# A change to a kernel

A Trainium2 kernel in raw Bass. Each change is traced through the code before it is run; then its result is given, and at the end why.

## The inputs

From the reference program:

~~~python
D_MODEL = 1024
BATCH = 1
SEQ = 512
DEPTH = 2
N_MIXERS = 3
ROPE_THETA = 500000.0
NORM_EPS = 1e-6
BLOCK = 128
NEG_INF = -1e30
SWA_HEADS = 16
SWA_KV_HEADS = 4
SWA_HEAD_DIM = D_MODEL // SWA_HEADS
SWA_GROUP = SWA_HEADS // SWA_KV_HEADS
SWA_WINDOW = 128
SWA_ROT = SWA_HEAD_DIM // 4
RWKV_HEAD_DIM = 64
RWKV_HEADS = D_MODEL // RWKV_HEAD_DIM
RWKV_DECAY_LORA = 64
RWKV_A_LORA = 64
RWKV_GATE_LORA = 160
RWKV_GN_EPS = 64e-5
MLA_HEADS = 16
MLA_NOPE = 64
MLA_ROPE = 32
MLA_V = 64
MLA_Q_LORA = 384
MLA_KV_LORA = 256
FFN_DIM = 2816
CONV_WIDTH = 3
F32 = jnp.float32
DEPTH_2 = 1
N_MEM = 256
A_HEADS = 4
A_HEAD_DIM = 64
A_V_DIM = 2 * A_HEAD_DIM
B_GROUPS = ((128, 1), (512, 4), (2048, 16))
B_HEADS_PER_GROUP = 4
B_HEAD_DIM = 128
C_HEADS = 4
C_HEAD_DIM = 128
N_BRANCHES = 3
BRANCH_WIDTH = 512
D_FF = -(-8 * D_MODEL // (3 * 256)) * 256
Q_BLOCK = 128
EPS = 1e-6
ALIBI_MAX_BIAS = 8.0
A_QK_COLS = A_HEADS * 2 * A_HEAD_DIM
A_V_COLS = A_HEADS * A_V_DIM
D_IN = sum(IN_SIZES)
def setup_inputs(seed=0):
    out = dict(first_inputs(seed))
    for name, value in second_inputs(seed + 1).items():
        if name != "x":
            out[name + "_2"] = value
    return out
def setup_inputs(seed=0):
    import zlib
    import numpy as np
    out = dict(_drawn_inputs(seed))
    spreads = {}
    factors = {'swa_q_gain': 6.419,
     'swa_k_gain': 5.587,
     'swa_sinks': 8.0,
     'rwkv_w1': 4.434,
     'rwkv_w2': 4.402,
     'rwkv_lnx_b': 7.229,
     'norm_mix_2': 4.928,
     'b_gate_2': 8.0,
     'a_q_norm_2': 8.0,
     'a_k_norm_2': 8.0,
     'a_lambda_q2_2': 44.368,
     'a_lambda_k2_2': 200.0,
     'a_subln_2': 29.43,
     'b_q_norm_2': 8.0,
     'b_k_norm_2': 8.0,
     'mem_norm_2': 8.0,
     'c_q_norm_2': 8.0,
     'c_k_norm_2': 8.0,
     'norm_ffn_2': 5.373}
    for name, (base, spread) in spreads.items():
        noise = np.random.default_rng([zlib.crc32(name.encode()), seed]).standard_normal(out[name].shape)
        drawn = base * np.exp(spread * noise) if base else spread * noise
        out[name] = __import__('jax').numpy.asarray(drawn.astype(out[name].dtype))
    for name, factor in factors.items():
        out[name] = (out[name] * factor).astype(out[name].dtype)
    return out
~~~

## The kernel

This version passes the check below. Parts that the changes do not touch are left out, as marked.

~~~python
import math
from contextlib import ExitStack
import numpy as np
import concourse.bass as bass
from concourse import mybir
F32 = mybir.dt.float32
F32R = mybir.dt.float32r
ALU = mybir.AluOpType
ACT = mybir.ActivationFunctionType
AX = mybir.AxisListType
P = 128
T = 512
D = 1024
KT = D // P
TT = T // P
FFN = 2816
FT = FFN // P
N_MEM = 256
# ... lines 19 to 23 left out
C = 64
# ... lines 25 to 78 left out
    before, upto = [], []
# ... lines 80 to 83 left out
    after = [np.where(half_ == q, i > t, i < t) for q in range(2)]
# ... lines 85 to 103 left out
CONST_SIZE = [sum(CONST_W[n] for n in s) for s in CONST_SETS]
# ... lines 105 to 110 left out
    def inc(self, ins, name):
        assert self.names[self.n % len(self.names)] == name, (name, self.names[self.n % len(self.names)])
        ins.then_inc(self.sem, 1)
        self.n += 1
    def wait(self, eng, j, name):
        eng.wait_ge(self.sem, j * len(self.names) + self.index[name] + 1)
# ... lines 117 to 119 left out
def build(nc, ctx, x_in, mem_in, w_in, vec_in, row_in, const_in, small_in, x_spill, out):
# ... lines 121 to 134 left out
    def at(off, *dims):
        n = int(np.prod(dims))
        assert off + n <= TOTAL, off + n
        v = arena[:, off:off + n]
        if len(dims) == 1:
            return v
        if len(dims) == 2:
            return v.rearrange("p (a b) -> p a b", a=dims[0])
        return v.rearrange("p (a b c) -> p a b c", a=dims[0], b=dims[1])
# ... lines 144 to 166 left out
        off = 0
# ... lines 168 to 172 left out
    def kview(buf, which, name):
        o, w = const(which, name)
        return buf[:, o:o + w]
    ident, ones, blk = (kview(kc, 0, n) for n in ("ident", "ones", "blk"))
# ... lines 177 to 179 left out
    banks = ctx.enter_context(nc.psum_tensor("banks", [P, 8 * 512], F32))
# ... lines 181 to 192 left out
    off = 0
# ... lines 194 to 197 left out
        for _, n in cut(kts):
# ... lines 199 to 216 left out
    def split_high(act, w):
# ... lines 218 to 223 left out
        act.activation(wsplit[w % SPLITS][0][:, 0:n], ring[w % RING][:, 0:n], ACT.Copy).then_inc(w_high, 1)
# ... lines 225 to 236 left out
    def unit_list():
        out_ = []
        def add(ph, **k):
# ... lines 240 to 266 left out
    NBUF = 8
# ... lines 268 to 270 left out
    M = Mem()
    M.nsq = at(NORM, 2, 512)
    M.nacc, M.nrs = at(NORM + 1024, 512), at(NORM + 1536, 512)
    o = BASE + 2 * KT * T
    M.score = at(o, NBUF, 512); o += NBUF * 512
    M.pts = at(o, 2, 512); o += 1024
    M.sq = at(o, 2, 512); o += 1024
    M.rs = at(o, 2, 512); o += 1024
    M.stmp = at(o, 2, 512); o += 1024
    M.qn = at(o, 2, 512); o += 1024
    M.t1 = at(o, 2, 512); o += 1024
    M.q = at(o, KT, T); o += KT * T
    M.k = at(o, 4, T); o += 4 * T
    M.v = at(o, TT, 256); o += TT * 256
    M.o = at(o, TT, D); o += TT * D
    kp_swa = at(o, CONST_SIZE[1]); o += CONST_SIZE[1]
    assert o <= NORM, o
    F = Mem()
    o = BASE + 2 * KT * T
    F.hid = pair(o, FT, T); o += 2 * FT * T
    F.sg = at(o, 2, 512); o += 1024
    F.stmp = at(o, 2, 512); o += 1024
    assert o <= NORM, o
    F.acc = at(NORM, 4, 512)
# ... lines 295 to 379 left out
    OUT_BANK = {"swa_o": 2, "a_o": 5, "b_o": 2, "c_o": 2}
# ... lines 381 to 400 left out
    def act_split(act, name, i, src, dst):
# ... lines 402 to 404 left out
        act.activation(dst[0], src((s0 + i) % 2), ACT.Copy).then_inc(act_high, 1)
    def dve_split(dve, name, i, src, dst):
        s0 = SG[name][0]
        dve.wait_ge(act_high, s0 + i + 1)
        dve.tensor_tensor(dst[1], src((s0 + i) % 2), dst[0].bitcast(F32), ALU.subtract).then_inc(act_low, 1)
# ... lines 410 to 422 left out
    R = Mem()
    R.k = at(XAT, KT, T)
    R.h = at(o, KT, T); R.xx = at(o + KT * T, KT, T)
    o += 2 * KT * T
    R.r = at(o, KT, T); o += KT * T
    R.v = at(o, TT, D); o += TT * D
    R.w1h = at(o, T); o += T
    R.a1h = at(o, T); o += T
    R.g1h = at(o, 2, T); o += 2 * T
    R.xv = [pair(o, KT, T), pair(o + 2 * KT * T, KT, T)]
    o += 4 * KT * T
    R.stmp = at(o, 2, T); o += 2 * T
    R.vt = at(o, T); o += T
    assert o <= TOTAL, o
    o = BASE
    R.w2 = [at(o + 2 * P * i, 2, P) for i in range(2)]
    o += 4 * P
    kp_rw = at(o, CONST_SIZE[2]); o += CONST_SIZE[2]
# ... lines 441 to 443 left out
    o = BASE + 4 * KT * T + 4 * T
    CORE = o
    R.AR, R.BK = [], []
    for i in range(2):
        R.AR.append([at(o + 1024 * d, NC, 2, C) for d in range(2)]); o += 2048
# ... lines 449 to 457 stand in the diff
    R.X = at(o, 2, C); o += P
    R.SA = at(o, 2, C); o += P
    R.S = at(o, 2, C); o += P
    R.SF = at(o, 2, C); o += P
    R.bp, R.zt = at(o, T), at(o + T, T); o += 2 * T
    R.F = [at(o + 16 * i, 2, NC) for i in range(2)]; o += 32
    R.E, R.cc, R.dd = at(o, 2, NC), at(o + 16, 2, NC), at(o + 32, 2, NC); o += 48
    R.bon = [at(o + 8 * i, 8) for i in range(2)]; o += 16
    R.m8, R.v8 = at(o, 8), at(o + 8, 8); o += 16
    assert o <= TOTAL, o
    R.g2 = at(CORE, 2, D)
    R.z = pair(CORE + 2 * D, KT, T)
    R.ztmp = at(CORE + 2 * D + 2 * KT * T, 2, T)
# ... lines 471 to 475 left out
    VARIANTS = [("rw_v", 3), ("rw_w1", 1), ("rw_r", 0), ("rw_a1", 4), ("rw_k", 2), ("rw_g1", 5)]
    N_KP = 2
    PRE_PE = ["ss", "sw0", "sa0", "sw1", "sa1"]
    PRE_ACT = ["ksq", "rn", "sw0", "sa0", "sw1", "sa1", "er0", "ea0", "ei0", "er1", "ea1", "ei1", "F"]
    PRE_DVE = ["mx", "kkn", "G0", "G1", "AR0", "AR1"]
# ... lines 481 to 493 stand in the diff
                 ("bonus_pe", BON_PE), ("bonus_dve", BON_DVE),
                 ("post_pe", POST_PE), ("post_act", POST_ACT), ("post_dve", POST_DVE),
                 ("inv_pe", INV_PE), ("inv_act", INV_ACT), ("inv_dve", INV_DVE), ("inv_pool", INV_POOL),
# ... lines 497 to 503 stand in the diff
        ch = c if d == 0 else TT - 1 - c
        return d, ch, 2 * ch + p
    w2_full = [sem(f"w2_full{i}") for i in range(2)]
    xx_ready = sem("xx_ready")
    def pe_rwkv(pe, tile, turn_values):
        for i, (name, _) in enumerate(VARIANTS):
            for k, t in enumerate(tiles_of[name]):
                def turn_last():
                    if name == "rw_v" and k:
                        turn_values("rw_v", k - 1, R.vt)
                    elif i == 1:
# ... lines 515 to 518 left out
        rp, ra, rd, rg, bp, bd, op, oa, od, p2, a2, d2, g2, pc, ac, dc, gc = steps()
        def ss(j, bank):
            ra.wait(pe, j, "ksq")
            rp.inc(pe.matmul(bank, blk, rn, start=True, stop=True), "ss")
        def lora(j, n, bank):
            d = int(n[2])
            src, i = (R.w1h, 0) if n[:2] == "sw" else (R.a1h, 1)
            pe.wait_ge(w2_full[j % 2], 16 * (j // 2 + 1))
            rp.inc(pe.matmul(bank, R.w2[j % 2][hf(d), i, :], src[hf(d), :], start=True, stop=True), n)
        def bonus(j, bank):
            bd.wait(pe, j, "rkk")
            for t in range(TT):
                mm = pe.matmul(bank[:, 2 * t:2 * t + 2], bprod[:, t * P:(t + 1) * P], half, start=True, stop=True)
            bp.inc(mm, "sum")
        def turn_y(j, n, bank):
            od.wait(pe, j, "bp" if n == "bt" else "yn")
            for t in range(TT):
                src = R.bp[:, t * P:(t + 1) * P] if n == "bt" else R.Y[j % 2][0][:, t, :, :].rearrange("p a b -> p (a b)")
                mm = pe.transpose(bank[:, t * P:(t + 1) * P], src, ident)
            op.inc(mm, n)
        def aux(i, q):
            j, slot = i // TT, 2 * (i % TT) + q
            bank = PP[1]
            if slot == 0 and j + 1 < KT:
                ss(j + 1, bank)
            elif 1 <= slot <= 4 and j + 1 < KT:
                lora(j + 1, PRE_PE[slot], bank)
            elif slot == 5:
                bonus(j, bank)
            elif slot >= 6 and j:
                turn_y(j - 1, POST_PE[slot - 6], bank)
        def aux_left(i, q):
# ... lines 551 to 555 left out
            elif slot == 5:
                bd.wait(pe, j, "bon")
            elif slot == 6 and j:
                oa.wait(pe, j - 1, "zt")
            elif slot == 7 and j:
                od.wait(pe, j - 1, "z")
        def scores(i):
            j, c = i // TT, i % TT
            AR, BK = R.AR[j % 2], R.BK[j % 2]
            if c == 0:
# ... lines 566 to 581 stand in the diff
                        d, ch, n = lane(c, q, p)
                        for h in range(2):
# ... lines 584 to 659 stand in the diff
                                   start=True, stop=True)
            pc.inc(mm, "SA")
            for h in range(2):
# ... lines 663 to 680 stand in the diff
                                   start=False, stop=True)
                if last and h == 0:
                    pc.inc(mm, "S")
            pc.inc(mm, "Y")
        eye = kview(kp_rw, 2, "eye64")
        ss(0, psum[0])
        for b, n in enumerate(PRE_PE[1:]):
            lora(0, n, psum[1 + b])
        for i in range(ITERS + 1):
            off, seq = i < ITERS, i > 0
# ... lines 691 to 734 stand in the diff
        pe.wait_ge(kp_full, 16 * N_KP)
        for j in range(KT):
            if j >= 2:
                pe.wait_ge(z_ready, j - 1)
            pe.matmul(psum[2 + j % 2][:, :], R.g2[:, 0, j * P:(j + 1) * P], R.g1h[:, 0, :], start=True, stop=False)
            pe.matmul(psum[2 + j % 2][:, :], R.g2[0:32, 1, j * P:(j + 1) * P], R.g1h[0:32, 1, :], start=False, stop=True) \
              .then_inc(sem("g_done"), 1)
    def act_rwkv(act, link, copy_tiles):
# ... lines 743 to 752 left out
        for i, (name, _) in enumerate(VARIANTS):
# ... lines 754 to 764 left out
        rp, ra, rd, rg, bp, bd, op, oa, od, p2, a2, d2, g2, pc, ac, dc, gc = steps()
        def ksq(j):
            if j:
                rd.wait(act, j - 1, "AR1")
            ra.inc(act.activation(rn, R.k[:, j, :], ACT.Square, scale=vcol("k_k", j)), "ksq")
# ... lines 770 to 782 left out
        def factor(j, n):
            if n == "F":
                ra.inc(act.activation(R.F[j % 2], R.E, ACT.Exp, bias=ZB, scale=-KAPPA), n)
                return
            d = int(n[2])
            inc, exc = G[d], sw[d]
            s = -KAPPA if d == 0 else KAPPA
            rd.wait(act, j, f"G{d}")
            if n[:2] == "er":
                i = act.activation(er[d], inc if d == 0 else exc, ACT.Exp, bias=ZB, scale=s)
            elif n[:2] == "ea":
                i = act.activation(ea[d], exc if d == 0 else inc, ACT.Exp, bias=ZB, scale=s)
            else:
                i = act.activation(ei[d], inc if d == 0 else exc, ACT.Exp, bias=ZB, scale=-s)
            ra.inc(i, n)
# ... lines 798 to 801 left out
        def shifted_bonus(j, bank):
# ... lines 803 to 805 left out
            oa.inc(act.activation(R.zt, bank, ACT.Identity, bias=vcol("lnx_b", j)), "zt")
        ksq(0)
        act.preload_act_table_set("natural_log_exp_and_others")
        norm_k(0)
        for b, n in enumerate(PRE_PE[1:]):
            sigmoid(0, n, psum[1 + b])
        for n in PRE_ACT[6:]:
            factor(0, n)
        for i in range(ITERS + 1):
# ... lines 815 to 826 stand in the diff
                for p in range(2):
# ... lines 828 to 883 stand in the diff
                outputs(1)
        rstd(KT - 1)
        shifted_bonus(KT - 1, psum[2])
        barrier(act, "gate")
        for j in range(KT):
            act_split(act, "z", j, lambda p: R.ztmp[:, p, :], R.z[j])
    def pool_rwkv(pool, advance):
# ... lines 891 to 900 left out
        for name, _ in VARIANTS:
# ... lines 902 to 908 left out
        pool.dma_start(kp_rw, const_in[:, sum(CONST_SIZE[:2]):sum(CONST_SIZE[:3])]).then_inc(kp_full, 16)
        pool.wait_ge(kp_full, 16)
        barrier(pool, "core")
        rp, ra, rd, rg, bp, bd, op, oa, od, p2, a2, d2, g2, pc, ac, dc, gc = steps()
        eye = kview(kp_rw, 2, "eye64")
# ... lines 914 to 930 left out
        def keep_state(it, q):
            j, c, st = it // TT, it % TT, 2 * it + q
            if st:
                dc.wait(pool, st - 1, "S")
            else:
                rd.wait(pool, 0, "mx")
            if c == 0 and q == 0:
                ra.wait(pool, j, "F")
# ... lines 939 to 946 left out
        for i in range(ITERS + 1):
            off, seq = i < ITERS, i > 0
            j, c = i // TT, i % TT
            more = j + 1 < KT
            if seq:
                keep_state(i - 1, 0)
            if off:
# ... lines 954 to 963 stand in the diff
                    k_a(j + 1, 0)
                if c == 2 and more:
                    k_a(j + 1, 1)
                if c == 3 and more:
                    b_k(j + 1, 0)
            if seq:
                keep_state(i - 1, 1)
            if off and c == 3 and more:
                b_k(j + 1, 1)
        barrier(pool, "gate")
        pool.dma_start(R.g2, small_in[:, 2 * D:4 * D].rearrange("p (a b) -> p a b", a=2)).then_inc(kp_full, 16)
    def dve_rwkv(dve, link, move_values):
# ... lines 976 to 984 left out
        for i, (name, mu) in enumerate(VARIANTS):
            for kt in range(KT):
# ... lines 987 to 992 left out
                dve.scalar_tensor_tensor(R.stmp[:, (SG["xv"][0] + n_) % 2, :], R.xx[:, kt, :], vcol("mu", 8 * mu + kt), h[:, kt, :],
                                         ALU.mult, ALU.add).then_inc(xv_ready, 1)
# ... lines 995 to 1001 left out
        barrier(dve, "core")
        rp, ra, rd, rg, bp, bd, op, oa, od, p2, a2, d2, g2, pc, ac, dc, gc = steps()
        lanes = kview(kp_rw, 2, "lane_mask").rearrange("p (q b) -> p q b", q=2)
        diag = kview(kp_rw, 2, "diag").rearrange("p (q b) -> p q b", q=2)
# ... lines 1006 to 1011 stand in the diff
            rp.wait(dve, j, "ss")
            rd.inc(dve.tensor_scalar(rn, bank, 1e-24, None, ALU.max), "mx")
        def kk(j):
            ra.wait(dve, j, "rn")
# ... lines 1016 to 1018 left out
        def decay_sums(j, d):
            ra.wait(dve, j, f"sw{d}")
            rd.wait(dve, j, "kkn")
            if j:
                rg.wait(dve, j - 1, "BK1")
                ra.wait(dve, j - 1, "F")
# ... lines 1025 to 1054 left out
        def y_mean(j):
            ac.wait(dve, 2 * (TT * j + TT - 1) + 1, "Y")
# ... lines 1057 to 1086 left out
        def spread(i, slot):
            j, c = i // TT, i % TT
            more, prev = j + 1 < KT, j > 0
# ... lines 1090 to 1131 left out
            elif at_ == (3, "U3") and prev:
                y_normed(j - 1)
            elif at_ == (3, "U4") and more:
                a_(j + 1, 1)
            elif at_ == (3, "U5") and prev:
                y_out(j - 1, PP[1])
            elif at_ == (3, "U6") and more:
                r_(j + 1, 1)
        for i in range(ITERS + 1):
# ... lines 1141 to 1155 stand in the diff
                gc.wait(dve, st, "SF")
                if c_ == TT - 1 and q == 1:
                    dc.inc(dve.memset(R.S, 0.0), "S")
                    return
                pc.wait(dve, st, "S")
                for d in range(2):
                    n = lane(c_, q, d ^ q)[2]
                    s_ = dve.scalar_tensor_tensor(R.S[:, d, :], PP[d][:, P:P + C], R.F[it // TT % 2][:, d, n:n + 1], R.SF[:, d, :],
                                                  ALU.mult, ALU.add)
# ... lines 1165 to 1201 stand in the diff
        y_average(KT - 1)
        y_centre(KT - 1)
        y_square(KT - 1)
        y_var(KT - 1)
        y_normed(KT - 1)
# ... lines 1207 to 1218 left out
    def _(sp):
# ... lines 1220 to 1233 left out
    def _(pe):
        def tile(t, rhs, gate=None, mid=None):
            wait_bank(pe, t)
            for p, (b0, n) in zip(pieces_of[t], cut(kts_of[t])):
                pe.wait_ge(w_low, p + 1)
                hi, lo = wsplit[p % SPLITS]
                for b in range(n):
# ... lines 1241 to 1248 left out
                    mm = pe.matmul(dst, lo[:, c], x[0], start=False, stop=kt == kts_of[t] - 1)
                    if b == n - 1:
                        mm.then_inc(piece_done, 1)
# ... lines 1252 to 1269 left out
        def turn_values(name, f, src):
# ... lines 1271 to 1277 left out
            for q in range(src.shape[-1] // P):
                mm = pe.transpose(psum[6 + v % 2][:, q * P:(q + 1) * P], src[:, q * P:(q + 1) * P], ident)
            mm.then_inc(v_turned, 1)
        def project(names, rhs, gate=None):
            seq = [(name, f, t, N_MEM if name in ("c_k", "c_v") else T) for name in names
                   for f, t in enumerate(tiles_of[name])]
            def small(i):
                if 1 <= i <= len(seq):
                    name, f, _, width = seq[i - 1]
# ... lines 1287 to 1301 left out
        def attend(ph):
            us = units[ph]
            L = LAG[ph]
            A = att(ph)
            def scores(U):
# ... lines 1307 to 1311 left out
                if ph == "swa":
                    a = 64 * (h % 2)
                    lhs, rhs = M.q[a:a + 64, h // 2, qs], M.k[a:a + 64, h // 4, ks]
                elif ph == "a":
                    lhs, rhs = B.aq[64 * c:64 * c + 64, h, qs], B.ak[64 * c:64 * c + 64, h, ks]
                elif ph == "c":
                    lhs, rhs = B.cq[:, h, qs], B.ck[:, h, ks]
                else:
                    lhs, rhs = B.bq[:, g, qs], B.bk[:, g, ks]
                pe.matmul(psum[2 + u % 3][:, 0:U["n"] * P], lhs, rhs, start=True, stop=True).then_inc(AT_S, 1)
            def turn(U):
# ... lines 1323 to 1326 left out
                for b in range(U["n"]):
                    mm = pe.transpose(psum[5 + u % 2][:, b * P:(b + 1) * P], A.score[:, u % NBUF, b * P:(b + 1) * P], ident)
                mm.then_inc(AT_PT, 1)
            def pv(U):
# ... lines 1331 to 1334 left out
                for b in range(U["n"]):
# ... lines 1336 to 1344 left out
                    mm = pe.matmul(psum[7][:, 0:v.shape[-1]], A.pts[:, u % 2, b * P:(b + 1) * P], v,
                                   start=U["first"] and b == 0, stop=U["last"] and b == U["n"] - 1)
                mm.then_inc(AT_V, 1)
            last = {"swa": "swa_k", "a": "a_k", "c": "c_q"}.get(ph, f"b_k{ph[-1]}")
            pe.wait_ge(HN_OUT if ph == "swa" else HN_Q, hn[last] + len(tiles_of[last]))
# ... lines 1350 to 1359 left out
        def turn_out(name, src, n, after=None):
            for f in range(n):
# ... lines 1362 to 1366 left out
                for q in range(TT):
                    mm = pe.transpose(psum[OUT_BANK[name] + f % 2][:, q * P:(q + 1) * P], src(f, q), ident)
                mm.then_inc(turned, 1)
# ... lines 1370 to 1373 left out
        def ffn(L):
            name = ("ch0", "ch1", "ffn")[L]
            fm(f"up{L}", h_split, gate=lambda kt: wait_split(pe, name, kt))
            fm(f"down{L}", lambda kt: F.hid[kt], gate=lambda kt: wait_split(pe, f"hid{L}", kt))
# ... lines 1378 to 1425 left out
    def _(act):
# ... lines 1427 to 1430 left out
        def hn_tiles(name, n, group, width=T, src=None):
            h0 = hn[name]
            s = att(name)
            for i in range(n):
                H = h0 + i
                if src is None:
                    t = tiles_of[name][i]
                    wait_tile(act, t)
                    bank = bank_of(t)
                else:
                    bank = src(i)
                if H >= 2:
                    act.wait_ge(HN_ST, H - 1)
                act.activation(s.sq[:, H % 2, 0:width], bank[:, 0:width], ACT.Square).then_inc(HN_SQ, 1)
# ... lines 1445 to 1452 left out
        def copy_tiles(name, dst, func=ACT.Copy, only=None, buffers=2):
# ... lines 1454 to 1464 left out
        def square(name, j, src, width=T):
            n = NORMS.index(name)
            i = KT * n + j
            if n and name != "mem":
                act.wait_ge(x_ready, NXB[name] + j + 1)
            if i >= 2:
                act.wait_ge(N_ACC, i - 1)
            act.activation(M.nsq[:, i % 2, 0:width], src[:, j, :], ACT.Square).then_inc(N_SQ, 1)
# ... lines 1473 to 1492 left out
        def attend(ph):
            us = units[ph]
            L = LAG[ph]
# ... lines 1496 to 1529 left out
        def ffn(L):
            if L < 2:
                for n, t in enumerate(tiles_of[f"up{L}"]):
# ... lines 1533 to 1542 left out
                    if g:
# ... lines 1544 to 1547 left out
                        act.activation(F.sg[:, m % 2, :], F.acc[:, (44 * L + 2 * i) % 4, :], ACT.Silu).then_inc(sem("silu"), 1)
                        if i:
                            act_split(act, f"hid{L}", i - 1, lambda p: F.stmp[:, p, :], F.hid[i - 1])
            else:
                for n, t in enumerate(tiles_of["up2"]):
                    i = n // 2
                    advance(t)
                    if n % 2 == 0:
# ... lines 1556 to 1558 left out
                        act.activation(F.sg[:, i % 2, :], bank_of(t)[:, :], ACT.Silu).then_inc(glu_gate, 1)
# ... lines 1560 to 1593 left out
        def values(name, width=T):
            h = {"b_v1": "b0", "b_v2": "b1", "b_v3": "b2", "c_v": "b3"}.get(name)
            if h:
                act.wait_ge(AT_V, units[h][-1]["u"] + 1)
            copy_tiles(name, lambda k: (B.pts[:, (VT[name][0] + k) % 2, 0:width], P))
# ... lines 1599 to 1651 left out
    def _(pool):
        link = linker(pool, pool_chain)
        def add_square(name, j, width=T):
# ... lines 1655 to 1663 left out
            else:
                pool.wait_ge(N_ACC, i)
                pool.tensor_tensor(a, a, s, ALU.add).then_inc(N_ACC, 1)
# ... lines 1667 to 1727 left out
    def _(dve):
        link = linker(dve, dve_chain)
        def norm(name, src=xT, dst=None, tmp=None, width=T):
# ... lines 1731 to 1743 left out
        def hn_tiles(name, n, gain, dst, rope=False, width=T, src=None, after=None):
            h0 = hn[name]
            s = att(name)
            def rotate(i):
# ... lines 1748 to 1754 left out
                dve.tensor_tensor(d, d, tw, ALU.add).then_inc(HN_OUT, 1)
# ... lines 1756 to 1772 left out
        def move_values(name, dst, only=None):
# ... lines 1774 to 1783 left out
        def add_x(name):
            for k, t in enumerate(tiles_of[name]):
                wait_tile(dve, t)
                dve.tensor_tensor(xT[:, k, :], bank_of(t)[:, :], xT[:, k, :], ALU.add).then_inc(x_ready, 1)
        def attend(ph):
            us = units[ph]
            L = LAG[ph]
# ... lines 1791 to 1793 left out
            for s in range(len(us) + L + 2):
                r = s - L - 2
                if 0 <= r < len(us) and us[r]["last"]:
# ... lines 1797 to 1805 left out
                    elif ph == "a":
# ... lines 1807 to 1809 left out
                        else:
                            link(dve.tensor_tensor(ri, ri, lam, ALU.mult))
                            dve.wait_ge(AT_D, U["G"])
                            dve.scalar_tensor_tensor(B.O4[:, qb, h * P:(h + 1) * P], psum[7][:, 0:P], ri, B.tA,
                                                     ALU.mult, ALU.add).then_inc(AT_D, 1)
# ... lines 1815 to 1822 left out
                if s < len(us):
# ... lines 1824 to 1828 left out
                    if ph == "c":
                        dve.tensor_reduce(mx, bank, AX.X, ALU.max).then_inc(AT_M, 1)
                    else:
# ... lines 1832 to 1839 left out
                        dve.tensor_tensor_reduce(out=A.score[:, u % NBUF, 0:w], in0=bank, in1=bias, scale=1.0,
                                                 scalar=3 * NEG, op0=ALU.add, op1=ALU.max, accum_out=mx).then_inc(AT_M, 1)
                    if U["last"]:
# ... lines 1843 to 1848 left out
                        else:
                            a = (u - 2) % 12
                            dve.tensor_reduce(nm, mxc[:, a:a + 3], AX.X, ALU.max, negate=True).then_inc(AT_N, 1)
        def ffn(L):
# ... lines 1853 to 1855 left out
            for i in range(FT):
                tmp = F.stmp[:, (SG[f"hid{L}"][0] + i) % 2, :]
                dve_free(dve, f"hid{L}", i)
                if L < 2:
                    for g in range(2):
# ... lines 1861 to 1865 left out
                        dve.scalar_tensor_tensor(a[:, 0:T - 1], b[:, 1:T], vcol("conv_w", L * 132 + 88 + g * FT + i),
                                                 a[:, 0:T - 1], ALU.mult, ALU.add).then_inc(conv_done, 1)
# ... lines 1868 to 2018 left out
    col = lambda v: np.asarray(v).reshape(-1, P).T
    two = lambda v: np.concatenate([v, v])[:, None]
# ... lines 2021 to 2055 left out
~~~

## The check

Each version is built for the chip and then run in the instruction-level simulator with its race detector on. The run must end, and the outputs must be finite and agree with the reference within bounds. A version can fail by a data race, a semaphore race, a deadlock, NaN or inf, wrong values, a read of memory that it has not written, or a refusal by the build. The simulator fills memory that was never written with NaN and refuses most reads of bytes that still belong to an earlier tile. The race detector takes semaphore waits and drains, with what follows from them, as order. Queue order serves between TensorE's matmuls and transposes, except in the row-tile case below; on another engine it does not order a compute instruction's write after an earlier compute instruction's read, whatever the distance. It also counts as data races, when nothing orders them, two engines on one PSUM bank and 32-partition quadrant, reads included; two matmuls from different row tiles of one tiling mode into one bank and quadrant; and two Pool instructions in which different Q7 cores both read or both write the same 16 partitions, the cores being counted from each operand's start partition. A wait on an engine's compute instruction covers its earlier compute instructions. Most reads of SBUF or PSUM bytes last written under another tensor's name are refused, padding included.

## Change 1, to the kernel above

~~~diff
--- before.py
+++ after.py
@@ -449,9 +449,11 @@
         R.BK.append([[at(o + 1024 * d + 512 * i_, T) for i_ in range(2)] for d in range(2)]); o += 2048
     R.Y = [[at(o + 1024 * i + 512 * d, TT, 2, C) for d in range(2)] for i in range(2)]; o += 2048
     R.AM = [at(o + 768 * i, 2, 2, 3 * C) for i in range(2)]; o += 2 * 768
-    R.TK = [at(o + 768 * i, 2, 384) for i in range(2)]; o += 2 * 768
+    R.TK = [at(o + 512 * i, 2, 256) for i in range(2)]; o += 1024
     R.U = [at(o + 256 * i, 2, 2, C) for i in range(2)]; o += 512
     R.D = at(o, 2, 2, C); o += 256
+    R.DF = at(o, 2, C); o += P
+    R.E2, R.E4 = at(o, 2, C), at(o + P, 2, C); o += 2 * P
     R.NM = at(o, 2, 3, P); o += 768
     R.P2 = at(o, 2, 2, P); o += 512
     R.P4 = at(o, 2, 2, P); o += 512
@@ -481,13 +483,11 @@
     PRE_POOL = ["kd0", "kd1", "BK0", "BK1", "kds"]
     BON_PE, BON_DVE = ["sum"], ["rkk", "bon"]
     POST_PE, POST_ACT, POST_DVE = ["bt", "yt"], ["rstd", "zt"], ["bp", "ysum", "var", "yn", "z"]
-    two = lambda *s: [f"{n}_{h}" for n in s for h in range(2)]
-    INV_PE = ["NT", "A"] + two("S1") + ["S2_0", "U2_0", "S2_1", "U2_1", "S3_0", "U3_0", "S3_1", "U3_1"] + \
-        two("T", "U4", "Q1", "U5", "Q2", "U6")
-    INV_ACT = two("S1", "S2", "S3", "T", "Q1", "Q2")
-    INV_DVE = two("DT", "D", "M", "U2", "U3", "U4", "U5", "U6")
-    INV_POOL = two("U1")
-    SEQ_PE, SEQ_ACT, SEQ_DVE, SEQ_POOL = ["R", "SA", "S", "Y"], ["SA", "Y"], ["X", "S"], ["SF"]
+    INV_PE = ["NT", "A", "S1", "S2", "U2", "S3", "U3", "T", "U4", "Q1", "U5", "Q2", "U6"]
+    INV_ACT = ["S1", "S2", "U2", "S3", "U3", "T", "U4", "Q1", "Q2"]
+    INV_DVE = ["NM", "DF", "D", "M", "S1", "S2", "U2", "S3", "U3", "U4", "Q1", "U5", "Q2", "U6"]
+    INV_POOL = ["U1", "E2", "E4"]
+    SEQ_PE, SEQ_ACT, SEQ_DVE, SEQ_POOL = ["V", "R", "SA", "S", "Y"], ["X", "SA", "Y"], ["S"], ["SF"]
     def steps():
         return [Steps(sem("core_" + n), l) for n, l in
                 (("pre_pe", PRE_PE), ("pre_act", PRE_ACT), ("pre_dve", PRE_DVE), ("pre_pool", PRE_POOL),
@@ -497,7 +497,7 @@
                  ("seq_pe", SEQ_PE), ("seq_act", SEQ_ACT), ("seq_dve", SEQ_DVE), ("seq_pool", SEQ_POOL))]
     ITERS = KT * TT
     PI, PJ, PX, PP = psum[0:2], psum[2:4], psum[4:6], psum[6:8]
-    both_x = banks[:, 4 * 512:6 * 512].rearrange("p (h b) -> p h b", h=2)
+    both_i, both_j, both_x = (banks[:, 1024 * k:1024 * k + 1024].rearrange("p (h b) -> p h b", h=2) for k in range(3))
     hf = lambda i: slice(64 * i, 64 * i + 64)
     def lane(c, q, p):
         d = p ^ q
@@ -566,16 +566,25 @@
                 rd.wait(pe, j, "AR1")
                 rg.wait(pe, j, "BK1")
             if i:
-                a2.wait(pe, i - 1, "Q2_1")
+                a2.wait(pe, i - 1, "Q2")
+                d2.wait(pe, i - 1, "Q2")
             for q in range(2):
                 for p in range(2):
                     d, ch, n = lane(c, q, p)
                     for h in range(2):
                         mm = pe.matmul(PJ[h][hf(p), C * q:C * q + C], AR[d][hf(h), n, 0, :], BK[d][0][hf(h), C * n:C * n + C],
                                        start=True, stop=True)
+            for q in range(2):
+                for p in range(2):
+                    d, ch, n = lane(c, q, p)
+                    mm = pe.matmul(PJ[1][hf(1 - p), P + C * (1 - q):P + C * (2 - q)], BK[d][0][hf(1), C * n:C * n + C],
+                                   AR[d][hf(1), n, 0, :], start=True, stop=True)
             p2.inc(mm, "NT")
+        def lane_scores(i):
+            j, c = i // TT, i % TT
+            AR, BK = R.AR[j % 2], R.BK[j % 2]
             if i:
-                d2.wait(pe, i - 1, "U6_1")
+                d2.wait(pe, i - 1, "U6")
             for k in range(2):
                 for q in range(2):
                     for p in range(2):
@@ -584,76 +593,99 @@
                             mm = pe.matmul(PI[h][hf(p), 256 * q + P * k:256 * q + P * k + P], BK[d][k][hf(h), C * n:C * n + C],
                                            AR[d][hf(h), n, :, :].rearrange("p a b -> p (a b)"), start=True, stop=True)
             p2.inc(mm, "A")
-        def product(bank, col, lhs, rhs):
+        def product(into, col, lhs, rhs):
             for q in range(2):
+                for r in range(2):
+                    for h in range(2):
+                        mm = pe.matmul(into[h][hf(r ^ h), col + C * q:col + C * q + C], lhs(hf(r), h, q), rhs(hf(r), h, q),
+                                       start=True, stop=True)
+            return mm
+        def half_of(buf, k):
+            return lambda r, h, q: buf[r, h, k, C * q:C * q + C]
+        def square(i, s):
+            if s == 1:
+                d2.wait(pe, i, "D")
+                m, mt = (lambda r, h, q: R.D[r, h, q, :]), half_of(R.NM, 0)
+            else:
+                a2.wait(pe, i, f"S{s - 1}")
+                d2.wait(pe, i, f"S{s - 1}")
+                src = R.P2 if s == 2 else R.P4
+                m, mt = half_of(src, 0), half_of(src, 1)
+            if s < 3:
+                product(PJ, 0, mt, m)
+                mm = product(PJ, P, m, mt)
+            else:
+                mm = product(PJ, 0, m, mt)
+            p2.inc(mm, f"S{s}")
+        def grow(i, s):
+            u = lambda r, h, q: R.U[i % 2][r, h, q, :]
+            if s == 2:
+                d2.wait(pe, i, "M")
+                g2.wait(pe, i, "U1")
+                g2.wait(pe, i, "E2")
+                lhs = lambda r, h, q: R.E2[r, q, :] if h else R.P2[r, 0, 1, C * q:C * q + C]
+            elif s == 3:
+                d2.wait(pe, i, "U2")
+                a2.wait(pe, i, "U2")
+                g2.wait(pe, i, "E4")
+                lhs = lambda r, h, q: R.E4[r, q, :] if h else R.P4[r, 0, 1, C * q:C * q + C]
+            elif s == 4:
+                a2.wait(pe, i, "S3")
+                d2.wait(pe, i, "S3")
+                a2.wait(pe, i, "U3")
+                d2.wait(pe, i, "U3")
+                lhs = lambda r, h, q: R.D[r, h, q, :]
+            else:
+                a2.wait(pe, i, f"Q{s - 4}")
+                d2.wait(pe, i, f"Q{s - 4}")
+                lhs, u = half_of(R.P2, 1), half_of(R.P2, 0)
+            p2.inc(product(PI, 0, lhs, u), f"U{s}")
+        def merge(i, m):
+            u = lambda r, h, q: R.U[i % 2][r, h, q, :]
+            if m == 1:
+                a2.wait(pe, i, "T")
+                a2.wait(pe, i, "U4")
+                d2.wait(pe, i, "U4")
+            else:
+                d2.wait(pe, i, "U5")
+            product(PJ, 0, half_of(R.NM, m), u)
+            p2.inc(product(PJ, P, u, lambda r, h, q: eye[r, :]), f"Q{m}")
+        def tokens(i):
+            j, c = i // TT, i % TT
+            a2.wait(pe, i, "S3")
+            d2.wait(pe, i, "S3")
+            for d in range(2):
+                ch = lane(c, 0, d)[1]
+                for k in range(2):
+                    mm = pe.transpose(PJ[d][:, P * k:P * k + P], R.BK[j % 2][d][k][:, ch * P:(ch + 1) * P], ident)
+            p2.inc(mm, "T")
+        def read_values(it, q):
+            c, st = it % TT, 2 * it + q
+            if st:
+                ac.wait(pe, st - 1, "Y")
+            for h in range(2):
                 for p in range(2):
-                    mm = pe.matmul(bank[hf(p), col + C * q:col + C * q + C], lhs(hf(p), q), rhs(hf(p), q), start=True, stop=True)
-            return mm
-        def half_of(buf, h, k):
-            return lambda r, q: buf[r, h, k, C * q:C * q + C]
-        def square(i, h, s):
-            if s == 1:
-                d2.wait(pe, i, f"D_{h}")
-                m, mt = (lambda r, q: R.D[r, h, q, :]), half_of(R.NM, h, 0)
-            else:
-                a2.wait(pe, i, f"S{s - 1}_{h}")
-                src = R.P2 if s == 2 else R.P4
-                m, mt = half_of(src, h, 0), half_of(src, h, 1)
-            if s < 3:
-                product(PJ[h], 0, mt, m)
-                mm = product(PJ[h], P, m, mt)
-            else:
-                mm = product(PJ[h], 0, m, mt)
-            p2.inc(mm, f"S{s}_{h}")
-        def grow(i, h, s):
-            u = lambda r, q: R.U[i % 2][r, h, q, :]
-            if s == 2:
-                d2.wait(pe, i, f"M_{h}")
-                g2.wait(pe, i, f"U1_{h}")
-                lhs = half_of(R.P2, h, 1)
-            elif s == 3:
-                d2.wait(pe, i, f"U2_{h}")
-                lhs = half_of(R.P4, h, 1)
-            elif s == 4:
-                d2.wait(pe, i, f"U3_{h}")
-                lhs = lambda r, q: R.D[r, h, q, :]
-            else:
-                a2.wait(pe, i, f"Q{s - 4}_{h}")
-                lhs, u = half_of(R.P2, h, 1), half_of(R.P2, h, 0)
-            p2.inc(product(PI[h], 0, lhs, u), f"U{s}_{h}")
-        def merge(i, h, m):
-            u = lambda r, q: R.U[i % 2][r, h, q, :]
-            if m == 1:
-                a2.wait(pe, i, f"T_{h}")
-            d2.wait(pe, i, f"U{m + 3}_{h}")
-            product(PJ[h], 0, half_of(R.NM, h, m), u)
-            p2.inc(product(PJ[h], P, u, lambda r, q: eye[r, :]), f"Q{m}_{h}")
-        def tokens(i, h):
-            j, c = i // TT, i % TT
-            a2.wait(pe, i, f"S3_{h}")
-            ch = lane(c, 0, h)[1]
-            for k in range(2):
-                pe.transpose(PJ[h][:, P * k:P * k + P], R.BK[j % 2][h][k][:, ch * P:(ch + 1) * P], ident)
-            v = lambda r, q: R.v[r, lane(c, q, r.start // 64)[1], j * P + C * h:j * P + C * h + C]
-            p2.inc(product(PJ[h], 2 * P, lambda r, q: R.AM[i % 2][r, h, q, C:2 * C], v), f"T_{h}")
+                    mm = pe.matmul(PX[h][hf(p), 0:C], R.AM[it % 2][hf(p), h, q, C:2 * C], values(it, c, q, p, h),
+                                   start=True, stop=False)
+            pc.inc(mm, "V")
         def read_state(it, q):
             j, c, st = it // TT, it % TT, 2 * it + q
             if st:
                 dc.wait(pe, st - 1, "S")
-                ac.wait(pe, st - 1, "Y")
+            pc.wait(pe, st, "V")
             for k in range(2):
                 for p in range(2):
                     d, ch, n = lane(c, q, p)
                     for h in range(2):
                         mm = pe.matmul(PX[h][hf(p), C * k:C * k + C], R.AR[j % 2][d][hf(h), n, k, :], R.S[hf(h), d, :],
-                                       start=True, stop=k == 0)
+                                       start=k == 1, stop=k == 0)
             pc.inc(mm, "R")
         def values(it, c, q, p, h):
             return R.v[hf(p), lane(c, q, p)[1], it // TT * P + C * h:it // TT * P + C * h + C]
         def solve(it, q):
             c, st = it % TT, 2 * it + q
-            d2.wait(pe, it, "U6_1")
-            dc.wait(pe, st, "X")
+            d2.wait(pe, it, "U6")
+            ac.wait(pe, st, "X")
             for h in range(2):
                 for p in range(2):
                     mm = pe.matmul(PP[0][hf(p), C * h:C * h + C], R.U[it % 2][hf(p), h, q, :], R.X[hf(p), h, :],
@@ -663,18 +695,20 @@
                 for p in range(2):
                     pe.matmul(PX[h][hf(p), C:2 * C], R.AM[it % 2][hf(p), h, q, 2 * C:3 * C], values(it, c, q, p, h),
                               start=False, stop=False)
-        def advance_state(it, q):
+        def push_state(it, q):
             c, st = it % TT, 2 * it + q
             ac.wait(pe, st, "SA")
-            last = c == TT - 1 and q == 1
-            for k in (() if last else (1, 0)):
+            if c == TT - 1 and q == 1:
+                return
+            for k in (1, 0):
                 for h in range(2):
                     for d in range(2):
                         g = d ^ q
                         mm = pe.matmul(PP[d][hf(h), P:P + C], R.TK[it % 2][hf(g), d, P * k + C * h:P * k + C * h + C],
                                        values(it, c, q, g, h) if k else R.SA[hf(g), h, :], start=k == 1, stop=k == 0)
-            if not last:
-                pc.inc(mm, "S")
+            pc.inc(mm, "S")
+        def outputs(it, q):
+            last = it % TT == TT - 1 and q == 1
             for h in range(2):
                 for p in range(2):
                     mm = pe.matmul(PX[h][hf(p), C:2 * C], R.AM[it % 2][hf(p), h, q, 0:C], R.SA[hf(p), h, :],
@@ -691,44 +725,51 @@
             if off:
                 scores(i)
             if seq:
+                read_values(i - 1, 0)
+            if off:
+                lane_scores(i)
+            if seq:
                 read_state(i - 1, 0)
             if off:
-                aux(i, 0)
-                square(i, 0, 1)
-                square(i, 1, 1)
+                square(i, 1)
             if seq:
                 solve(i - 1, 0)
             if off:
-                for s in (2, 3):
-                    for h in range(2):
-                        square(i, h, s)
-                        grow(i, h, s)
+                aux(i, 0)
+                square(i, 2)
+                grow(i, 2)
                 aux_left(i, 0)
             if seq:
-                advance_state(i - 1, 0)
+                push_state(i - 1, 0)
             if off:
-                tokens(i, 0)
-                tokens(i, 1)
-                grow(i, 0, 4)
-                grow(i, 1, 4)
+                square(i, 3)
+                grow(i, 3)
+            if seq:
+                outputs(i - 1, 0)
+            if off:
+                tokens(i)
+            if seq:
+                read_values(i - 1, 1)
+            if off:
+                grow(i, 4)
             if seq:
                 read_state(i - 1, 1)
             if off:
                 aux(i, 1)
-                for h in range(2):
-                    merge(i, h, 1)
-                for h in range(2):
-                    grow(i, h, 5)
+                merge(i, 1)
             if seq:
                 solve(i - 1, 1)
             if off:
-                for h in range(2):
-                    merge(i, h, 2)
-                for h in range(2):
-                    grow(i, h, 6)
+                grow(i, 5)
                 aux_left(i, 1)
             if seq:
-                advance_state(i - 1, 1)
+                push_state(i - 1, 1)
+            if off:
+                merge(i, 2)
+            if seq:
+                outputs(i - 1, 1)
+            if off:
+                grow(i, 6)
         turn_y(KT - 1, "bt", psum[2])
         turn_y(KT - 1, "yt", psum[3])
         barrier(pe, "gate")
@@ -815,12 +856,16 @@
             off, seq = i < ITERS, i > 0
             j, c = i // TT, i % TT
             more = j + 1 < KT
-            def ev(name, h, dst, n):
-                p2.wait(act, i, f"{name}_{h}")
-                a2.inc(act.activation(dst, PJ[h][:, 0:n], ACT.Copy), f"{name}_{h}")
+            flat = lambda v: v.rearrange("p a b -> p (a b)")
+            def ev(name, src, dst):
+                p2.wait(act, i, name)
+                a2.inc(act.activation(dst, src, ACT.Copy), name)
+            def rhs(q):
+                pc.wait(act, 2 * (i - 1) + q, "R")
+                ac.inc(act.activation(R.X, both_x[:, :, 0:C], ACT.Copy), "X")
             def solved(q):
                 pc.wait(act, 2 * (i - 1) + q, "SA")
-                ac.inc(act.activation(R.SA.rearrange("p a b -> p (a b)"), PP[0][:, 0:P], ACT.Copy), "SA")
+                ac.inc(act.activation(flat(R.SA), PP[0][:, 0:P], ACT.Copy), "SA")
             def outputs(q):
                 it = i - 1
                 pc.wait(act, 2 * it + q, "Y")
@@ -828,56 +873,58 @@
                     d, ch, n = lane(it % TT, q, p)
                     o_ = act.activation(R.Y[it // TT % 2][d][hf(p), ch, :, :], both_x[hf(p), :, C:2 * C], ACT.Copy)
                 ac.inc(o_, "Y")
-            flat = lambda v: v.rearrange("p a b -> p (a b)")
+            if off and c == 0 and more:
+                ksq(j + 1)
+            if seq:
+                rhs(0)
             if off:
-                if c == 0 and more:
-                    ksq(j + 1)
-                for h in range(2):
-                    ev("S1", h, flat(R.P2[:, h, :, :]), 256)
+                ev("S1", PJ[0][:, 0:256], flat(R.P2[:, 0, :, :]))
+            if seq:
+                solved(0)
+            if off:
                 if c == 1 and more:
                     sigmoid(j + 1, "sa0", PP[1])
                 if c == 2 and more:
                     sigmoid(j + 1, "sa1", PP[1])
                 if c == 3 and j:
                     shifted_bonus(j - 1, PP[1])
-            if seq:
-                solved(0)
-            if off:
-                for h in range(2):
-                    ev("S2", h, flat(R.P4[:, h, :, :]), 256)
+                ev("S2", PJ[0][:, 0:256], flat(R.P4[:, 0, :, :]))
+                ev("U2", PI[1][:, 0:P], flat(R.U[i % 2][:, 1, :, :]))
                 if c == 3 and more:
                     factor(j + 1, "er1")
-                for h in range(2):
-                    ev("S3", h, flat(R.D[:, h, :, :]), P)
+                ev("S3", PJ[0][:, 0:P], flat(R.D[:, 0, :, :]))
+                ev("U3", PI[1][:, 0:P], flat(R.U[i % 2][:, 1, :, :]))
                 if c == 0 and more:
                     norm_k(j + 1)
                 if c == 2 and more:
                     factor(j + 1, "er0")
+            if seq:
+                outputs(0)
+            if off:
+                ev("T", both_j[:, :, 0:256], R.TK[i % 2])
+                ev("U4", PI[1][:, 0:P], flat(R.U[i % 2][:, 1, :, :]))
+                if c == 2 and more:
+                    factor(j + 1, "ea0")
                 if c == 3 and more:
                     factor(j + 1, "ea1")
             if seq:
-                outputs(0)
+                rhs(1)
             if off:
-                for h in range(2):
-                    ev("T", h, R.TK[i % 2][:, h, :], 384)
-                if c == 2 and more:
-                    factor(j + 1, "ea0")
                 if c == 3 and more:
                     factor(j + 1, "ei1")
-                    factor(j + 1, "F")
-                for h in range(2):
-                    ev("Q1", h, flat(R.P2[:, h, :, :]), 256)
                 if c == 0 and more:
                     sigmoid(j + 1, "sw0", PP[1])
                 if c == 1 and more:
                     sigmoid(j + 1, "sw1", PP[1])
+                ev("Q1", PJ[0][:, 0:256], flat(R.P2[:, 0, :, :]))
             if seq:
                 solved(1)
             if off:
                 if c == 2 and more:
                     factor(j + 1, "ei0")
-                for h in range(2):
-                    ev("Q2", h, flat(R.P2[:, h, :, :]), 256)
+                if c == 3 and more:
+                    factor(j + 1, "F")
+                ev("Q2", PJ[0][:, 0:256], flat(R.P2[:, 0, :, :]))
                 if c == 2 and j:
                     rstd(j - 1)
             if seq:
@@ -954,10 +1001,15 @@
                 if c == 0 and j + 2 < KT:
                     rp.wait(pool, j, "sa1")
                     load_w2(j + 2)
-                for h in range(2):
-                    d2.wait(pool, i, f"D_{h}")
-                    g2.inc(pool.tensor_tensor(R.U[i % 2][:, h, :, :], R.D[:, h, :, :],
-                                              eye.unsqueeze(1).to_broadcast([P, 2, C]), ALU.add), f"U1_{h}")
+                d2.wait(pool, i, "D")
+                pool.tensor_tensor(R.U[i % 2][:, 0, :, :], R.D[:, 0, :, :], eye.unsqueeze(1).to_broadcast([P, 2, C]), ALU.add)
+                for q in range(2):
+                    u_ = pool.tensor_tensor(R.U[i % 2][:, 1, q, :], R.DF[:, 1 - q, :], eye, ALU.add)
+                g2.inc(u_, "U1")
+                for s, src, dst in ((1, R.P2, R.E2), (2, R.P4, R.E4)):
+                    d2.wait(pool, i, f"S{s}")
+                    g2.inc(pool.tensor_tensor(dst, src[:, 1, 1, :].rearrange("p (q b) -> p q b", q=2),
+                                              eye.unsqueeze(1).to_broadcast([P, 2, C]), ALU.add), f"E{2 * s}")
                 if c == 0:
                     k_sum(j)
                 if c == 1 and more:
@@ -1006,6 +1058,7 @@
         below = const(2, "diag_t")[0]
         below = kp_rw[:, below:below + 3 * P].rearrange("p (m b) -> p m b", m=3)
         reset = kview(kp_rw, 2, "reset")
+        eye = kview(kp_rw, 2, "eye64")
         c8 = lambda v: v.rearrange("p (c t) -> p c t", c=NC)
         flat = lambda v: v.rearrange("p a b -> p (a b)")
         def floor_k(j, bank):
@@ -1141,15 +1194,16 @@
             off, seq = i < ITERS, i > 0
             j, c = i // TT, i % TT
             more = j + 1 < KT
+            us = R.U[i % 2].rearrange("p h q b -> p h (q b)")
             def add_u(s):
-                for h in range(2):
-                    p2.wait(dve, i, f"U{s}_{h}")
-                    u = flat(R.U[i % 2][:, h, :, :])
-                    d2.inc(dve.tensor_tensor(u, PI[h][:, 0:P], u, ALU.add), f"U{s}_{h}")
-            def add_values(q):
-                it = i - 1
-                pc.wait(dve, 2 * it + q, "R")
-                dc.inc(dve.tensor_tensor(R.X, both_x[:, :, 0:C], R.TK[it % 2][:, :, 2 * P + C * q:2 * P + C * q + C], ALU.add), "X")
+                p2.wait(dve, i, f"U{s}")
+                d2.inc(dve.tensor_tensor(us[:, 0, :], PI[0][:, 0:P], us[:, 0, :], ALU.add), f"U{s}")
+            def add_both(s):
+                p2.wait(dve, i, f"U{s}")
+                d2.inc(dve.tensor_tensor(us, both_i[:, :, 0:P], us, ALU.add), f"U{s}")
+            def ev(name, dst):
+                p2.wait(dve, i, name)
+                d2.inc(dve.tensor_copy(dst, PJ[1][:, 0:256]), name)
             def new_state(q):
                 it = i - 1
                 st, c_ = 2 * it + q, it % TT
@@ -1165,37 +1219,37 @@
                 dc.inc(s_, "S")
             if off:
                 p2.wait(dve, i, "NT")
-                for h in range(2):
-                    d2.inc(dve.tensor_tensor(R.NM[:, h, :, :], PJ[h][:, 0:P].unsqueeze(1).to_broadcast([P, 3, P]), below, ALU.mult),
-                           f"DT_{h}")
+                d2.inc(dve.tensor_tensor(R.NM, both_j[:, :, 0:P].unsqueeze(2).to_broadcast([P, 2, 3, P]),
+                                         below.unsqueeze(1).to_broadcast([P, 2, 3, P]), ALU.mult), "NM")
+                d2.inc(dve.tensor_tensor(flat(R.DF), PJ[1][:, P:2 * P], flat(diag), ALU.mult), "DF")
                 p2.wait(dve, i, "A")
-                four = [PI[h].rearrange("p (q b) -> p q b", q=2) for h in range(2)]
-                for h in range(2):
-                    d2.inc(dve.tensor_tensor(R.D[:, h, :, :], four[h][:, :, 0:C], diag, ALU.mult), f"D_{h}")
-            if seq:
-                add_values(0)
-            if off:
-                for h in range(2):
-                    d2.inc(dve.tensor_tensor(R.AM[i % 2][:, h, :, :], four[h][:, :, C:4 * C], lanes, ALU.mult), f"M_{h}")
+                four = banks[:, 0:1024].rearrange("p (h q b) -> p h q b", h=2, q=2)
+                d2.inc(dve.tensor_tensor(R.D, four[:, :, :, 0:C], diag.unsqueeze(1).to_broadcast([P, 2, 2, C]), ALU.mult), "D")
+                d2.inc(dve.tensor_tensor(R.AM[i % 2], four[:, :, :, C:4 * C],
+                                         lanes.unsqueeze(1).to_broadcast([P, 2, 2, 3 * C]), ALU.mult), "M")
+                ev("S1", flat(R.P2[:, 1, :, :]))
                 spread(i, "M")
+                ev("S2", flat(R.P4[:, 1, :, :]))
                 add_u(2)
                 spread(i, "U2")
-                add_u(3)
             if seq:
                 new_state(0)
             if off:
+                p2.wait(dve, i, "S3")
+                d2.inc(dve.tensor_tensor(R.D[:, 1, :, :], PJ[1][:, 0:P].rearrange("p (q b) -> p q b", q=2),
+                                         eye.unsqueeze(1).to_broadcast([P, 2, C]), ALU.add), "S3")
+                add_u(3)
                 spread(i, "U3")
                 add_u(4)
                 spread(i, "U4")
-            if seq:
-                add_values(1)
-            if off:
-                add_u(5)
+                ev("Q1", flat(R.P2[:, 1, :, :]))
                 spread(i, "U5")
-                add_u(6)
+                add_both(5)
             if seq:
                 new_state(1)
             if off:
+                ev("Q2", flat(R.P2[:, 1, :, :]))
+                add_both(6)
                 spread(i, "U6")
         y_bonus(KT - 1)
         y_mean(KT - 1)
~~~

### Trace

1. The diff, hunk by hunk.
 - Allocation: `R.TK` shrinks from 2×768 to 2×512 words; `R.DF`, `R.E2` and `R.E4` are added.
 - Step lists: INV_* lose the per-head suffix, V joins SEQ_PE, and X moves from SEQ_DVE to SEQ_ACT.
 - Views: `both_i`, `both_j`, `both_x` over banks 0-5.
 - PE scores: an extra NT product goes to PJ[1] columns 128-255; `lane_scores` is split off.
 - PE body: `product` writes half `r ^ h`; `read_values` seeds PX; `push_state` and `outputs` are split.
 - PE loop: reordered.
 - ACT: takes X, the h=0 copies of PJ and the h=1 copies of PI.
 - Pool: U1 (with DF), then E2 and E4.
 - DVE: NM, DF, D, M, the h=1 copies and the adds. `add_values`, with its wait on "R", is removed.

2. Space: 512 words go from TK and 128 + 256 come in, so the total falls by 128 words. No limit question arises.

3. Do the `inc` assertions hold? PE runs NT, A, S1, S2, U2, S3, U3, T, U4, Q1, U5, Q2, U6, which is INV_PE. ACT runs S1, S2, U2, S3, U3, T, U4, Q1, Q2. DVE runs NM, DF, D, M, S1, S2, U2, S3, U3, U4, Q1, U5, Q2, U6. Pool runs U1, E2, E4. PE's sequence is V, R, SA, S, Y; on the last step of a head pair `push_state` returns early, and `outputs` increments "S" at h == 0. All lists match.

4. Do the swapped halves agree? For h=1, S1 lands in the other half. U1 for h=1 comes from DF, written at half 1-p and slot 1-q, where d = p^q is unchanged, so `diag` masks the right block; Pool maps slot 1-q back to q. U2 multiplies two swapped operands and lands unswapped. S2 is unswapped, so U3 lands swapped; S3 is swapped, and U4 returns unswapped. Q1 and Q2 give swapped operands, and U5 and U6 land unswapped before `add_both`. E2 and E4 carry the identity, so the h=1 results of U2 and U3 can be plain copies; for U4 DVE's S3 adds it to R.D. The values agree.

5. Do different row tiles meet in one bank and quadrant? In `product`, row tile r writes half r of bank h=0 and half 1-r of bank h=1, so each quadrant sees one row tile. NT used row tile 1 for both halves of PJ[1], but S1 waits on D, which follows DVE's wait on NT. A used row tile h; U2 waits on M, which follows A. In PX, V is row tile p and R is row tile h, unequal when p != h; `pc.wait(pe, st, "V")` orders them. Solve waits on X, which waits on R. Closed by these waits.

6. Does `start=k == 1` in `read_state` spoil the seeded group? The Trainium skill's PSUM page says a first_mm clears bits of the whole bank over the quadrants written. The k=0 matmuls, which accumulate on V, are all issued before the k=1 ones, and PSUM writes land in issue order. Columns 0-63 are already summed, and later accumulation goes to 64-127 only. It closes.

7. PSUM collisions: ACT reads PJ[0] and PI[1] while DVE reads PJ[1] and PI[0]. ACT's "T" reads both PJ banks, but `tokens` waited on d2 "S3". `add_both(5)` reads both PI banks; U5 waited on a2 "Q1", which follows ACT's U4. U6 waits on d2 "Q2", past U5. PP[0] alternates through SA, S and R. None is left unordered.

8. Pool and the new buffers: DF is written before D, and Pool waits on D. E2 waits on d2 S1 and E4 on d2 S2. Rewriting P2 at Q1 comes after PE waited for E2 and E4. ACT rewrites R.D[:, 0] at S3, after U2 waited on U1. The writers precede the first reads. DVE's 4-D views keep at most three free dims with legal broadcasts.

9. Deadlock: `aux(i, 0)` now follows solve, and ACT's sigmoids follow `solved(0)`; DVE's `spread(i, "M")` comes after S1 only. `rhs(0)` waits on R, issued before S1. The printed order has no cycle.

10. The removed `add_values` held `pc.wait(dve, 2 * it + q, "R")` on DVE. What relied on it? `new_state` writes R.S. The ordinary branch waits `pc.wait(dve, st, "S")`, after R, so it closes. The branch `if c_ == TT - 1 and q == 1: dc.inc(dve.memset(R.S, 0.0), "S")` has only `gc.wait(dve, st, "SF")` before it. PE's `read_state(it, 1)` reads `R.S[hf(h), d, :]`.

11. Middle trip, it = 3, i = 4: `off` is true. Before `new_state(1)` DVE waits p2 "Q1" and "U5", and PE issues `merge(i, 1)` after `read_state(i - 1, 1)`. A wait covers PE's earlier instructions, so the memset is ordered there.

12. Last trip, i = ITERS = 32, it = 31, c = 3, `off` false. DVE runs `new_state(0)` (st 62), then `new_state(1)` (st 63) with nothing between. After st 62's S, two things are released together: PE's `read_state(31, 1)` by `dc.wait(pe, 62, "S")`, and Pool's `keep_state(31, 1)` by `dc.wait(pool, 62, "S")`. PE reads R.S in its matmuls; Pool makes SF, and DVE then clears R.S. Before the diff `add_values(1)` waited R of st 63 here; now DVE waits only on Pool.

13. Could Pool carry the order? The printed waits of `keep_state` are dc "S" and, at c == 0 and q == 0, ra "F". Lines 939 to 946 are left out, and no printed line of that function waits on PE. DVE's wait of pc "S" for st 62 covers PE up to `push_state(31, 0)`, before the read. By the printed lines PE's read and DVE's memset of R.S are unordered.

14. Forecast: every other new access closes on a wait. The memset of R.S in the final trip, against `read_state` of step 63, is the one left open. It would show as a data race on any schedule, since the detector takes semaphores as order. The remaining doubt is a PE wait inside the unseen Pool lines.

Verdict before the run: it fails with a data race (chance of passing: 27 in 100).

### Result

The version failed with a data race.

~~~text
RaceCondition: Single-core race (core 0)
WRITE(arena_49) without proper synchronization with prior op READ(arena_49) which is PE instruction #9974, but this WRITE is only synchronized with PE instructions through #9959.
Prior Instruction I-13067 :  PE Matmult out=[dt.float32@banks_set+264256:[[4096, 64], [1, 64]]] in=[dt.float32@arena_49_set+51232:[[53168, 64], [1, 64]], dt.float32@arena_49_set+40288:[[53168, 64], [1, 64]]] start_tensor_calc=True stop_tensor_calc=False tile_size=(64, 64) tile_position=(0, 64) 
Current Instruction I-30886 : DVE Memset wait:S[core_seq_pool]>=64 out=[dt.float32@arena_49_set+51232:[[53168, 128], [1, 128]]] mode=Const constant=0  update:S[core_seq_dve]++1
~~~

## Trying a fix

Steps 10 and 12 found this: `S[core_seq_pool]>=64` is SF of st 63. PE #9959 is the S matmul of st 62; four Y, four V and seven R matmuls reach #9974. The final memset needs R of st 63, as `add_values(1)` supplied; its own branch is the narrowest place.

~~~diff
--- before.py
+++ after.py
@@ -1210,4 +1210,5 @@
                 gc.wait(dve, st, "SF")
                 if c_ == TT - 1 and q == 1:
+                    pc.wait(dve, st, "R")
                     dc.inc(dve.memset(R.S, 0.0), "S")
                     return
~~~

R of st 63 increments on the last `read_state` matmul, so the wait covers every PE read of `R.S`. PE reaches it after S of step 62, which DVE has already issued, so no cycle arises. In earlier trips DVE's wait on U5 already covers R. No step list or space changes. The remaining risk is a race in what runs after the reported memset, partly in left-out lines; most of the run had already passed the detector. Chance of passing: 88 in 100.

The patched version passed the check.

The run confirms that the R wait before the memset removes the reported race, and this run shows no second fault; the patched version was not run on a chip. It cures the fault. The order added is only what the final trip lacked, since earlier trips had it through U5. It gives up only the freedom for DVE's memset to run ahead of PE's reads there, and keeps the change. The ordinary branch already waits on "S", so the printed code shows no other place to mend.

## Why change 1 failed

The rule that decides is the check's: only waits and drains, with what follows from them, order DVE's write after PE's read. Before the change the addition for X ran on DVE and its wait protected the memset too; the change moved that wait to ACT, in `rhs`, which in the final trip nothing on DVE's path to the memset follows. The Trainium skill's architecture overview calls unsynchronized access to one memory a real hazard, so on a chip PE could read zeros for the state; no chip run shows it.

The trace in hindsight. Step 12 decided it, with the exact trip, step and buffer; step 10 found the lost wait and step 11 rightly cleared the middle trips. A false phrase: step 12's "two things are released together". PE's read also stands behind `read_values`, which waits `ac.wait(pe, st - 1, "Y")` for st 62, while the path of Pool and DVE to the memset shows no such wait, so the read can lag further. Step 13's list of the printed waits of `keep_state` leaves out `rd.wait(pool, 0, "mx")`, which serves st 0 alone and changes nothing here. The step also rested on left-out lines 939 to 946; the message settles that doubt, since it shows how far DVE is synchronized with PE. Step 7's phrase that PP[0] "alternates through SA, S and R" is wrong as a list of what the bank holds: R is written to the `PX` banks, and it orders PP[0] because `read_state` waits for DVE's "S" on PE ahead of `solve`. The patched version shows no failure under the other doubts closed in steps 5 to 9.

To carry over. When work moves from one engine to another, list the waits that go with it and find every later read or write on the old engine that they also ordered. Test the last loop trip apart, where other waits may drop out.
